# A change to a kernel

A Trainium2 kernel in raw Bass. Each change is traced through the code before it is run; then its result is given, and at the end why.

## The inputs

From the reference program:

~~~python
D_MODEL = 2048
BATCH = 1
SEQ = 256
DEPTH = 2
D_MIX = D_MODEL
ATTN_HEAD_DIM = 64
ATTN_Q_HEADS = (D_MIX // 2) // ATTN_HEAD_DIM
ATTN_KV_HEADS = ATTN_Q_HEADS // 8
ATTN_Q_WIDTH = ATTN_Q_HEADS * ATTN_HEAD_DIM
ATTN_KV_WIDTH = ATTN_KV_HEADS * ATTN_HEAD_DIM
WINDOW = 128
ATTN_BLOCK = WINDOW
ROPE_THETA = 10000.0
HGRN_HEAD_DIM = 128
HGRN_HEADS = (D_MIX // 4) // HGRN_HEAD_DIM
HGRN_WIDTH = HGRN_HEADS * HGRN_HEAD_DIM
MLSTM_HEAD_DIM = 128
MLSTM_HEADS = (D_MIX // 4) // MLSTM_HEAD_DIM
MLSTM_WIDTH = MLSTM_HEADS * MLSTM_HEAD_DIM
MLSTM_CONV = 4
CHUNK = 64
IN_SIZES = (ATTN_Q_WIDTH, ATTN_KV_WIDTH, ATTN_KV_WIDTH,
            HGRN_WIDTH, HGRN_WIDTH, HGRN_WIDTH, HGRN_WIDTH,
            2 * MLSTM_WIDTH, MLSTM_WIDTH, MLSTM_WIDTH, MLSTM_HEADS, MLSTM_HEADS)
IN_DIM = sum(IN_SIZES)
MIX_OUT = ATTN_Q_WIDTH + HGRN_WIDTH + MLSTM_WIDTH
PEER_HEADS = 8
PEER_NKEYS = 128
PEER_EXPERTS = PEER_NKEYS * PEER_NKEYS
PEER_TOPK = 16
PEER_KEY_DIM = 256
TINY = 1e-30
def setup_inputs(seed: int = 0) -> dict:
    key = jax.random.key(seed)
    ks = jax.random.split(key, 17)
    def nrm(k, shape, scale):
        return jax.random.normal(k, shape, jnp.float32) * scale
    return {
        'x': nrm(ks[0], (BATCH, SEQ, D_MODEL), 1.0),
        'norm_mix': 1.0 + nrm(ks[1], (DEPTH, D_MODEL), 0.02),
        'w_in': nrm(ks[2], (DEPTH, D_MODEL, IN_DIM), D_MODEL ** -0.5),
        'w_out': nrm(ks[3], (DEPTH, MIX_OUT, D_MODEL), MIX_OUT ** -0.5),
        'attn_sinks': nrm(ks[4], (DEPTH, ATTN_Q_HEADS), 0.5),
        'hgrn_lb_logits': nrm(ks[5], (DEPTH, HGRN_WIDTH), 0.5),
        'hgrn_out_norm': 1.0 + nrm(ks[6], (DEPTH, HGRN_WIDTH), 0.02),
        'mlstm_conv': nrm(ks[7], (DEPTH, MLSTM_CONV, 2 * MLSTM_WIDTH), MLSTM_CONV ** -0.5),
        'mlstm_i_bias': nrm(ks[8], (DEPTH, MLSTM_HEADS), 0.1),
        'mlstm_f_bias': jnp.linspace(3.0, 6.0, MLSTM_HEADS, dtype=jnp.float32)[None, :]
                        + nrm(ks[9], (DEPTH, MLSTM_HEADS), 0.1),
        'norm_ffn': 1.0 + nrm(ks[10], (DEPTH, D_MODEL), 0.02),
        'peer_query': nrm(ks[11], (DEPTH, D_MODEL, PEER_HEADS * PEER_KEY_DIM), D_MODEL ** -0.5),
        'peer_sub_keys': nrm(ks[12], (DEPTH, 2, PEER_HEADS, PEER_NKEYS, PEER_KEY_DIM // 2),
                             (PEER_KEY_DIM // 2) ** -0.5),
        'peer_u': nrm(ks[13], (DEPTH, PEER_EXPERTS, D_MODEL), D_MODEL ** -0.5),
        'peer_v': nrm(ks[14], (DEPTH, PEER_EXPERTS, D_MODEL), PEER_TOPK ** -0.5),
        'norm_final': 1.0 + nrm(ks[15], (D_MODEL,), 0.02),
    }
def setup_inputs(seed=0):
    import zlib
    import numpy as np
    out = dict(_drawn_inputs(seed))
    spreads = {}
    factors = {'attn_sinks': 4.618,
     'hgrn_out_norm': 3.004,
     'mlstm_i_bias': 22.761,
     'norm_final': 7.534,
     'norm_ffn': 2.808}
    for name, (base, spread) in spreads.items():
        noise = np.random.default_rng([zlib.crc32(name.encode()), seed]).standard_normal(out[name].shape)
        drawn = base * np.exp(spread * noise) if base else spread * noise
        out[name] = jnp.asarray(drawn.astype(out[name].dtype))
    for name, factor in factors.items():
        out[name] = (out[name] * factor).astype(out[name].dtype)
    return out
~~~

## The kernel

This version passes the check below. Parts that the changes do not touch are left out, as marked.

~~~python
from contextlib import ExitStack
import numpy as np
import concourse.bass as bass
from concourse import mybir
ALU = mybir.AluOpType
ACT = mybir.ActivationFunctionType
F32 = mybir.dt.float32
F32R = mybir.dt.float32r
U32 = mybir.dt.uint32
I32 = mybir.dt.int32
AX_X = mybir.AxisListType.X
P = 128
SEQ, D, DEPTH = 256, 2048, 2
NB = SEQ // P
NC = D // P
# ... lines 16 to 19 left out
HEADS, NKEYS, TOPK = 8, 128, 16
# ... lines 21 to 28 left out
NO = D // 512
QC = NC // 4
# ... lines 31 to 40 left out
GROUPS = HEADS * NB
PICKS = HEADS * TOPK
URING, VRING, TILES = 6, 6, 4
SUMMED = 24
EARLY = 16
EARLY_RING = 2
DIAGS = 4
U_ROWS, V_ROWS = GROUPS * TOPK, GROUPS * TOPK
U_SLOT = [len(range(i, U_ROWS, URING)) for i in range(URING)]
# ... lines 50 to 56 stand in the diff
QUERY_AFTER = (0, 0, 0, 0, 16, 22, 28, 34, 48, 54, 60, 66)
CONST = {}
_at = 0
for _name, _n in (("ident", P), ("iota", NKEYS), ("causal", P), ("levels", NL * P), ("window", 2 * P), ("cos", NB * 32),
# ... lines 61 to 64 left out
KEPT = P + NKEYS
# ... lines 66 to 88 left out
    def __init__(self, sem, per_layer, start=0):
        self.sem, self.per_layer, self.start = sem, per_layer, start
    def upto(self, layer, n):
        return layer * self.per_layer + (n + self.start)
def trunk(nc, x, norm_mix, w_in, w_out, attn_sinks, hgrn_lb_logits, hgrn_out_norm, mlstm_conv, mlstm_i_bias,
          mlstm_f_bias, norm_ffn, peer_query, peer_sub_keys, peer_u, peer_v, norm_final, consts, out):
    with ExitStack() as ctx:
        def sb(name, shape, dt=F32):
            return ctx.enter_context(nc.sbuf_tensor(name, shape, dt))
        def signal(name, per_layer, start=0):
            return Signal(ctx.enter_context(nc.semaphore(name)), per_layer, start)
        cst = sb("cst", [P, KEPT + QC * 512])
        xs = sb("xs", [P, NB, D])
        hn = sb("hn", [P, NB, D])
# ... lines 103 to 115 left out
        gain = sb("gain", [P, D])
        work = sb("work", [P, 4 * NC * 256])
        PS = ctx.enter_context(nc.psum_tensor("PS", [P, 8, 512], F32))
# ... lines 119 to 125 left out
        qp_odd = sb("qp_odd", [P, 2 * SEQ])
# ... lines 127 to 130 left out
        ssq = sb("ssq", [P, NB, NO])
        rms = sb("rms", [P, NB])
        rstd = sb("rstd", [P, NB])
# ... lines 134 to 144 left out
        pre = sb("pre", [P, NB, PICKS])
        def const(name):
            a, b = CONST[name]
            return cst[:, a:b]
        ident = const("ident")
# ... lines 150 to 183 left out
        i12 = picks[:, 2 * PICKS:2 * PICKS + 2 * NB * PICKS].rearrange("p (b s k) -> p b s k", b=NB, s=2)
# ... lines 185 to 193 left out
        hot = cst[:, KEPT:KEPT + 4 * BATCH * NKEYS].rearrange("p (r w u n) -> p r w u n", r=2, w=2, u=BATCH)
        turned_picks = qp_odd[:, 0:3 * P].rearrange("p (w t) -> p w t", w=3)
# ... lines 196 to 229 left out
            return raw_loaded[p % RAWS].sem, raw_loaded[p % RAWS].upto(l, 16 * loads)
        def width(p):
# ... lines 232 to 237 stand in the diff
        consts_loaded = signal("consts_loaded", 16)
        x_loaded = [signal(f"x_loaded{b}", 0) for b in range(NB)]
        gain_loaded = signal("gain_loaded", 2 * 16)
# ... lines 241 to 250 left out
        wq_loaded = {name: signal(f"wq_{name}_loaded", 16 * QUERY_BUFFERS.count(name)) for name in ("raw0", "early", "raw2", "hi0", "lo0", "hi1", "lo1")}
# ... lines 252 to 259 stand in the diff
        normed = signal("normed", 2 + NO)
        slab_ready = signal("slab_ready", NO - 1)
        turned = signal("turned", 8 + 4 + 8)
        turned_dve = signal("turned_dve", 3 * 8)
        turned_act = signal("turned_act", 3 * 8)
# ... lines 265 to 312 left out
        first_natural = signal("first_natural", NB)
# ... lines 314 to 332 left out
        v_free = signal("v_free", V_ROWS - SUMMED)
# ... lines 334 to 339 stand in the diff
        picks_taken = signal("picks_taken", NB)
        hot0_ready = signal("hot0_ready", NHOT)
        hot1_ready = signal("hot1_ready", NHOT)
        built = signal("built", 2 * NHOT)
        evicted = signal("evicted", 2 * NHOT)
        tile_loaded = [signal(f"tile_loaded{i}", TILE_SLOT[i] * 16) for i in range(TILES)]
        tiles_used = signal("tiles_used", NKEYS, start=1)
        early_used = signal("early_used", EARLY)
        dense_done = signal("dense_done", 1)
# ... lines 349 to 358 left out
        def _(sp):
            sp.dma_start(lb_rows, hgrn_lb_logits.rearrange("l (h p) -> (l h) p", p=P)).then_inc(const_loaded.sem, 16)
            sp.dma_start(cst[:, 0:KEPT], consts[:, 0:KEPT]).then_inc(const_loaded.sem, 16)
            sp.dma_start(xs[:, 0, :], x[0, 0:P, :]).then_inc(x_loaded[0].sem, 16)
            def load_piece(l, p):
# ... lines 364 to 368 left out
                src = layer_of(mat, l)[:, q * QC * P:(q + 1) * QC * P, :].rearrange("a (c p) n -> p (a c) n", p=P)
                m = n if j != KV else 2 * P
                sp.dma_start(dst[:, :, 0:m], src[:, :, c0:c0 + m]).then_inc(second_loaded.sem if p == 1 else raw_loaded[p % RAWS].sem, 16)
                if j == KV:
                    g = COLS["gates"]
                    sp.dma_start(dst[:, :, m:n], src[:, :, g:g + 2 * NH]).then_inc(raw_loaded[p % RAWS].sem, 16)
            for l in range(DEPTH):
                if l == 0:
                    stop_until(sp, "sp", idx_ready.sem, idx_ready.upto(l, 0))
                    sp.dma_start(gain[:].unsqueeze(1), layer_of(norm_mix, l).partition_broadcast(P)).then_inc(gain_loaded.sem, 16)
                if l == 0:
                    sp.dma_start(xs[:, 1, :], x[0, P:2 * P, :]).then_inc(x_loaded[1].sem, 16)
# ... lines 381 to 400 left out
                sp.dma_start(ffn_gain.unsqueeze(1), layer_of(norm_ffn, l).partition_broadcast(P)).then_inc(gain_loaded.sem, 16)
# ... lines 402 to 414 left out
                def tile_into(slot, i):
                    sp.dma_start(vtile[slot].unsqueeze(1), peer_v[l:l + 1, i * NKEYS:(i + 1) * NKEYS, 0:DENSE].rearrange("a p n -> p a n")
                                 ).then_inc(tile_loaded[slot].sem, 16)
                def load_early(i):
                    if i >= EARLY_RING:
                        stop_until(sp, "sp", early_used.sem, early_used.upto(l, i - EARLY_RING + 1))
                    tile_into(i % EARLY_RING, i)
                def load_tile(i):
                    if i >= TILES:
# ... lines 424 to 430 stand in the diff
                stop_until(sp, "sp", pieces_used.sem, pieces_used.upto(l, PIECES))
# ... lines 432 to 444 left out
                sp.dma_start(gain[:].unsqueeze(1), next_gain.partition_broadcast(P)).then_inc(gain_loaded.sem, 16)
                stop_until(sp, "sp", dotted.sem, dotted.upto(l, 2))
# ... lines 447 to 456 left out
            for b, n, part in ((0, 2, slice(0, D)), (1, 4, slice(0, D // 2)), (1, 6, slice(D // 2, D))):
                sp.wait_ge(normed.sem, normed.upto(DEPTH, n))
                sp.dma_start(out[0, b * P:(b + 1) * P, part], hn[:, b, part]).then_inc(stored.sem, 16)
            sp.wait_ge(stored.sem, 16 * 3)
        @block.tensor
        def _(pe):
            for s in (pieces_used, query_done, keyed, tiles_used):
                pe.sem_inc(s.sem, s.start)
            pe.wait_ge(const_loaded.sem, 32)
            pe.transpose(PS[:, 7, 0:DEPTH * NH], lb_rows, ident[0:DEPTH * NH, 0:DEPTH * NH]).then_inc(setup_turned.sem, 1)
# ... lines 467 to 480 stand in the diff
                for i, (a, b) in enumerate(((0, 0), (0, 1), (1, 0))):
                    mm = pe.matmul(dst, left[a], right[b], start=(first and i == 0), stop=(last and i == 2))
                return mm
            def project(l, p):
# ... lines 485 to 490 left out
                for i in range(QC):
                    c = QC * q + i
                    first, last = c == 0, c == NC - 1
# ... lines 494 to 502 left out
            for l in range(DEPTH):
                def nothing():
                    pass
                def conv_weights():
                    stop_until(pe, "pe", small_loaded.sem, small_loaded.upto(l, 4 * 16))
                    pe.transpose(PS[:, 7, 0:CONV * 2 * NH], conv_rows[:], ident[0:CONV * 2 * NH, 0:CONV * 2 * NH]).then_inc(conv_turned.sem, 1)
# ... lines 509 to 647 left out
                def turn_mixed(g):
                    pe.wait_ge(mixed.sem, mixed.upto(l, g - 1))
                    for b in range(NB):
                        if g > 2:
                            pe.wait_ge(turned_dve.sem, turned_dve.upto(l, 8 + NB * (g - 1) + b + 1))
# ... lines 653 to 661 left out
                pe.wait_ge(turned_dve.sem, turned_dve.upto(l, 8))
# ... lines 663 to 673 left out
                def turn_slab(g):
# ... lines 675 to 677 left out
                    for b in range(NB):
                        if g > 0:
                            pe.wait_ge(turned_dve.sem, turned_dve.upto(l, 16 + NB * (g - 1) + b + 1))
                        turn_block(g, b)
                def turn_last(b):
                    pe.wait_ge(last_ready.sem, last_ready.upto(l, b + 1))
                    pe.wait_ge(turned_dve.sem, turned_dve.upto(l, 16 + NB * (NO - 1)))
                    turn_block(NO - 1, b)
                pe.wait_ge(drained.sem, drained.upto(l, NS - 1))
                for p in range(IN_PIECES, PIECES):
# ... lines 688 to 692 left out
                    if o == 0:
                        pe.wait_ge(turned_dve.sem, turned_dve.upto(l, 8 + NB * (p % 4 + 1)))
# ... lines 695 to 704 left out
                ht = [m[:].bitcast(F32R) for m in hT]
                q_out = PS[:, 6:8, :].rearrange("p b (m t) -> p (b m) t", m=2)
                first_w = [[m[s][:].rearrange("p (c n) -> p c n", c=NC // 2).bitcast(F32R) for m in (hi, lo)] for s in range(2)]
# ... lines 708 to 714 stand in the diff
                    pe.wait_ge(first_natural.sem, first_natural.upto(l, b + 1))
                    for s in range(2):
                        t = pe.transpose(PS[:, 6, s * SEQ + b * P:s * SEQ + (b + 1) * P],
                                         qp_odd[:, (2 * b + s) * P:(2 * b + s + 1) * P], ident)
# ... lines 719 to 753 left out
                def key_scores(h):
# ... lines 755 to 757 left out
                    for b in range(NB):
                        for s in range(2):
                            mm = pe.matmul(PS[:, 5 - 5 * b, s * P:(s + 1) * P],
                                           qpT[h % 2][:, s * SEQ + b * P:s * SEQ + (b + 1) * P],
                                           keysT[:, s * HEADS + h, :], start=True, stop=True)
                    mm.then_inc(keyed.sem, 1)
                def turn_picks(b):
# ... lines 765 to 771 stand in the diff
                    m = b * NHOT + n
                    if b == 0:
                        pe.wait_ge(hot0_ready.sem, hot0_ready.upto(l, n + 1))
                    else:
                        pe.wait_ge(hot1_ready.sem, hot1_ready.upto(l, n + 1))
# ... lines 777 to 782 left out
                def sum_row(r):
                    pe.wait_ge(diag_ready.sem, diag_ready.upto(l, r + 1))
                    pe.wait_ge(v_loaded[r % VRING].sem, v_loaded[r % VRING].upto(l, 16 * (r // VRING + 1)))
                    for o in range(2):
# ... lines 787 to 796 stand in the diff
                    pe.wait_ge(tile_loaded[s].sem, tile_loaded[s].upto(l, 16 * (i // EARLY_RING + 1)))
                def tile_landed(i):
                    s = i % TILES
                    before = EARLY // EARLY_RING if s < EARLY_RING else 0
                    pe.wait_ge(tile_loaded[s].sem, tile_loaded[s].upto(l, 16 * (before + i // TILES + 1)))
                every, quarter = ((0, 0), (0, 1), (1, 0)), NC // 4
                pe.wait_ge(wq_lo_ready.sem, wq_lo_ready.upto(l, 1))
                pe.wait_ge(turned_dve.sem, turned_dve.upto(l, 16 + NB * (NO - 1)))
# ... lines 805 to 809 left out
                pe.wait_ge(turned_act.sem, turned_act.upto(l, 16 + NB * (NO - 1) + 1))
# ... lines 811 to 813 left out
                pe.wait_ge(turned_dve.sem, turned_dve.upto(l, 16 + NB * (NO - 1) + 1))
                first_block(0, range(3 * quarter, NC), ((1, 0),)).then_inc(first_done.sem, 1)
# ... lines 816 to 819 left out
                first_block(1, range(2, NC // 2), every).then_inc(query_done.sem, 1)
                pe.wait_ge(turned_dve.sem, turned_dve.upto(l, 16 + NB * NO))
                first_block(1, range(NC // 2, NC), every).then_inc(query_done.sem, 1)
# ... lines 823 to 833 left out
                for n in range(NHOT):
                    build(0, n)
                    if n < SUMMED:
                        sum_row(n)
# ... lines 838 to 858 stand in the diff
        @block.scalar
        def _(act):
# ... lines 861 to 867 stand in the diff
            def round_piece(l, p):
# ... lines 869 to 871 left out
                elif p == 0:
                    act.wait_ge(tiles_used.sem, tiles_used.upto(l, 0) if l == 0 else tiles_used.upto(l - 1, 48))
# ... lines 874 to 880 left out
            act.activation(hn[:, 0, :], xs[:, 0, :], ACT.Square, accum_out=ss[:, 0:1]).then_inc(sumsq_ready.sem, 1)
# ... lines 882 to 885 left out
            act.activation(hn[:, 1, :], xs[:, 1, :], ACT.Square, accum_out=ss[:, 1:2]).then_inc(sumsq_ready.sem, 1)
# ... lines 887 to 891 left out
            for l in range(DEPTH):
# ... lines 893 to 897 left out
                def drain(j):
                    round_to(4 * j + 6)
                    act.wait_ge(pieces_used.sem, pieces_used.upto(l, 4 * (j + 1)))
                    name = SLABS[j][0]
                    p = pair(j)
                    pt = p.rearrange("p b (m t) -> p (b m) t", m=2)
                    if name == "fh":
                        act.activation(cum, pt, ACT.Sigmoid)
                        a = act.activation(kk, pt, ACT.Sigmoid, scale=-1.0)
                    elif name == "qh":
                        a = act.activation(silq, pt, ACT.Silu)
                    elif name in ("qa0", "qa1"):
                        c = 512 * int(name[2])
                        a = act.activation(qraw[:, :, c:c + 512], p, ACT.Copy)
                    elif name == "kv":
                        act.activation(gnat[:], p[:, :, 256:256 + 2 * NH], ACT.Copy)
                        a = act.activation(kvraw, p[:, :, 0:256], ACT.Copy)
                    elif name in ("qkm0", "qkm1"):
                        m = 4 * int(name[3])
                        a = act.activation(cin[:, m:m + 4, :], pt, ACT.Copy)
                    elif name == "ih":
                        a = act.activation(vh, p, ACT.Copy)
                    elif name == "vm":
                        a = act.activation(vaug[:, :, :, 0:P], p.rearrange("p b (h n) -> p b h n", h=NH), ACT.Copy)
                    elif name == "gh":
                        a = act.activation(gsilu, p, ACT.Silu)
                    else:
                        a = act.activation(om_sig, p, ACT.Sigmoid)
                    a.then_inc(drained.sem, 1)
# ... lines 927 to 936 left out
                def batch_exps(n):
# ... lines 938 to 942 left out
                    for i in range(nh):
                        h = h0 + i
                        a = act.activation(pr[:, i, :], pr[:, i, :], ACT.Exp, bias=nmx[:, b, h:h + 1], scale=DH ** -0.5,
                                           accum_out=rowsum[:, b, h:h + 1])
# ... lines 947 to 949 left out
                    act.activation(probsT, bank(4, 2), ACT.Copy).then_inc(probs_taken.sem, 1)
# ... lines 951 to 972 left out
                act.activation(kT.rearrange("p k t -> p (k t)"), bank(4), ACT.Copy).then_inc(qk_taken_act.sem, 1)
# ... lines 974 to 990 left out
                def take_mixed(g):
# ... lines 992 to 994 left out
                    for b in range(NB):
                        if g < 2:
                            act.activation(hT[0][:, 4 * g:4 * g + 4, b * P:(b + 1) * P].bitcast(F32R),
                                           hn[:, b, 512 * g:512 * (g + 1)].rearrange("p (c t) -> p c t", c=4), ACT.Copy
                                           ).then_inc(turned_act.sem, 1)
# ... lines 1000 to 1003 left out
                act.activation(osq.rearrange("p b h n -> p (b h n)"), bank(4, 2), ACT.Square).then_inc(hgrn_sq.sem, 1)
# ... lines 1005 to 1019 left out
                def round_first(j):
# ... lines 1021 to 1027 left out
                    act.activation(hi[s][:].rearrange("p (c n) -> p c n", c=NC // 2).bitcast(F32R),
                                   first_raw[r][:, s * NC // 2:(s + 1) * NC // 2, :], ACT.Copy).then_inc(wq_hi_ready.sem, 1)
                def square_block(o, b):
                    return act.activation(squares[:, b, o * 512:(o + 1) * 512], xs[:, b, o * 512:(o + 1) * 512], ACT.Square,
                                          accum_out=ssq[:, b, o:o + 1])
# ... lines 1033 to 1036 left out
                def take_block(g, b):
                    act.wait_ge(turned.sem, turned.upto(l, 12 + NB * g + b + 1))
                    act.activation(hT[0][:, 4 * g:4 * g + 4, b * P:(b + 1) * P].bitcast(F32R),
                                   bank(slab_bank(g, b)).rearrange("p (c t) -> p c t", c=4), ACT.Copy).then_inc(turned_act.sem, 1)
                def take_slab(g):
                    act.wait_ge(pieces_used.sem, pieces_used.upto(l, PIECES - 3 + g))
# ... lines 1043 to 1049 stand in the diff
                    act.activation(q, t, ACT.Copy).then_inc(first_taken.sem, 1)
                act.activation(rms[:], ones[:, 0:NB], ACT.Sqrt)
                for o in range(NO - 1):
# ... lines 1053 to 1069 left out
                square_block(NO - 1, 1).then_inc(sumsq_ready.sem, 1)
# ... lines 1071 to 1077 left out
                def take_odd():
                    act.wait_ge(query_done.sem, query_done.upto(l, 4))
                    act.activation(qpT[1], bank(7), ACT.Copy).then_inc(query_taken.sem, 1)
                def take_query(h):
# ... lines 1082 to 1085 left out
                    act.activation(qpT[h % 2], bank(6 + h % 2), ACT.Copy).then_inc(query_taken.sem, 1)
                def keep_scores(h):
                    if h == 0:
                        act.wait_ge(first_keyed.sem, first_keyed.upto(l, 2))
                        act.wait_ge(wq_lo_ready.sem, wq_lo_ready.upto(l, 4))
# ... lines 1091 to 1096 stand in the diff
                def gelu(b):
                    act.wait_ge(dotted.sem, dotted.upto(l, b + 1))
                    act.activation(pre[:, b, :], pre[:, b, :], ACT.Gelu, scale=rstd[:, b:b + 1]).then_inc(gelued.sem, 1)
                def take_picks(b):
                    act.wait_ge(picks_turned.sem, picks_turned.upto(l, b + 1))
                    if b == 0:
                        act.activation(turned_picks[:, 0, :], PS[:, 7, 0:P], ACT.Copy)
                        act.activation(turned_picks[:, 1:3, :], PS[:, 7, P:3 * P].rearrange("p (w t) -> p w t", w=2), ACT.Copy, scale=-1.0)
                        act.drain().then_inc(picks_taken.sem, 1)
                    else:
                        act.activation(turned_picks, PS[:, 7, 0:3 * P].rearrange("p (w t) -> p w t", w=3), ACT.Copy
                                       ).then_inc(picks_taken.sem, 1)
# ... lines 1109 to 1115 stand in the diff
                    act.drain()
                    both = hot[:, n % 2].rearrange("p w u n -> p (w u n)")
                    act.activation(both, both, ACT.Relu, bias=1.0, scale=-1.0)
                    act.drain()
                    for u in range(BATCH):
# ... lines 1121 to 1123 left out
                def diagonal(r):
                    if r >= DIAGS:
                        act.wait_ge(v_summed.sem, v_summed.upto(l, r - DIAGS + 1))
                    act.activation(diag[:, r % DIAGS, :], ident, ACT.Copy, scale=pre[:, 0, r:r + 1]).then_inc(diag_ready.sem, 1)
                def evict(b, n):
# ... lines 1129 to 1139 stand in the diff
                    keep_scores(2 * i + 1)
                    take_query(2 * i + 2)
                    keep_scores(2 * i + 2)
                    take_query(2 * i + 3)
# ... lines 1144 to 1149 stand in the diff
                for n in range(1, NHOT):
                    make_hot(n)
                    evict(0, n - 1)
                    if n < SUMMED:
# ... lines 1154 to 1160 left out
                for n in range(NHOT):
                    evict(1, n)
                act.activation(rms[:], ones[:, 0:NB], ACT.Sqrt)
# ... lines 1164 to 1182 stand in the diff
            experts = peer_u.rearrange("l e d -> (l e) d")
            halves_v = peer_v.rearrange("l e (c n) -> (l e c) n", c=2)
            for l in range(DEPTH):
                def fetch_u(r):
                    b, k = r // PICKS, r % PICKS
# ... lines 1188 to 1201 left out
                def fetch_v(r):
# ... lines 1203 to 1205 left out
                    if r >= VRING + SUMMED:
                        stop_until(pool, "pool", v_free.sem, v_free.upto(l, r - VRING - SUMMED + 1))
# ... lines 1208 to 1225 left out
        def _(dve):
            def bc(ap, shape):
                return ap.to_broadcast(shape)
# ... lines 1229 to 1259 left out
            def variance(b, stage):
                dve.wait_ge(sumsq_ready.sem, stage)
                cols = slice(b, b + 1)
                dve.tensor_reduce(ss[:, cols], ssq[:, cols, 0:2], AX_X, ALU.add)
                dve.drain()
                dve.tensor_scalar(ss[:, cols], ss[:, cols], 1.0 / D, EPS, ALU.mult, ALU.add).then_inc(var_ready.sem, 1)
            def invert(b, stage):
                cols = slice(0, NB) if b is None else slice(b, b + 1)
# ... lines 1268 to 1285 stand in the diff
            def split_piece(l, p):
# ... lines 1287 to 1289 left out
                dve.tensor_tensor(lo[p % LOS][:, 0:width(p)].bitcast(F32R), landing(p)[:, 0:width(p)], hi[p % HIS][:, 0:width(p)],
                                  ALU.subtract).then_inc(lo_ready.sem, 1)
            def first_variance(b):
                dve.wait_ge(sumsq_ready.sem, b + 1)
# ... lines 1294 to 1304 stand in the diff
            for l in range(DEPTH):
# ... lines 1306 to 1389 left out
                for i in range(NL + 1):
# ... lines 1391 to 1398 left out
                    if i == NL - 1:
                        dve.wait_ge(drained.sem, drained.upto(l, 3))
                        dve.tensor_tensor(gnat[:], gnat[:], bc(gate_bias[:], [P, NB, 2 * NH]), ALU.add).then_inc(gates_nat.sem, 1)
# ... lines 1402 to 1565 left out
                def take_mixed(g):
                    for b in range(NB):
                        if g < 2:
                            hi_part, lo_part = (h[:, 4 * g:4 * g + 4, b * P:(b + 1) * P] for h in hT)
# ... lines 1570 to 1593 left out
                def split_first(j):
# ... lines 1595 to 1598 left out
                    lo_part, hi_part = (m[s][:].rearrange("p (c n) -> p c n", c=NC // 2) for m in (lo, hi))
# ... lines 1600 to 1614 left out
                def take_block(g, b):
                    hi_part, lo_part = (h[:, 4 * g:4 * g + 4, b * P:(b + 1) * P] for h in hT)
                    dve.wait_ge(turned_act.sem, turned_act.upto(l, 16 + NB * g + b + 1))
                    dve.tensor_tensor(lo_part.bitcast(F32R), bank(slab_bank(g, b)).rearrange("p (c t) -> p c t", c=4), hi_part,
                                      ALU.subtract).then_inc(turned_dve.sem, 1)
# ... lines 1620 to 1637 left out
                def mean_square():
                    dve.wait_ge(sumsq_ready.sem, sumsq_ready.upto(l, 1))
                    dve.tensor_reduce(ss[:], ssq[:], AX_X, ALU.add)
                    dve.drain()
                    dve.tensor_scalar(ss[:], ss[:], 1.0 / D, EPS, ALU.mult, ALU.add).then_inc(var_ready.sem, 1)
# ... lines 1643 to 1652 left out
                def top_keys(g, s):
                    b, h = g // HEADS, g % HEADS
                    source = PS[:, 5, s * P:(s + 1) * P] if b == 0 else scores1[:, h, s * P:(s + 1) * P]
# ... lines 1656 to 1683 left out
                def choose_halves(g, ks=slice(0, TOPK)):
# ... lines 1685 to 1691 left out
                    k4 = [P, 2, n, TOPK]
# ... lines 1693 to 1706 left out
                def choose_early():
# ... lines 1708 to 1714 left out
                    dve.wait_ge(sumsq_ready.sem, sumsq_ready.upto(l, 1))
# ... lines 1716 to 1727 left out
                def dots(g, ks):
                    b = g // HEADS
                    for k in ks:
# ... lines 1731 to 1737 stand in the diff
                    choose_first(g + 1)
                    dots(g, [k + 1])
# ... lines 1740 to 1763 left out
                def finish_dots(b):
                    dve.drain().then_inc(dotted.sem, 1)
                    dve.tensor_scalar(idx[:, b, :], pair_id, layer_base[:, 1:2], 2.0, ALU.add, ALU.mult)
                    dve.drain().then_inc(vidx_ready.sem, 1)
                def activate(b):
                    dve.wait_ge(gelued.sem, gelued.upto(l, b + 1))
                    dve.tensor_tensor(pre[:, b, :], pre[:, b, :], tops[:, b, :], ALU.mult)
                    dve.drain().then_inc(act_ready.sem, 1)
# ... lines 1772 to 1783 stand in the diff
                    x = xs[:, b, DENSE:D]
                    dve.scalar_tensor_tensor(out=x, in0=vrow[r % VRING], scalar=pre[:, b, k:k + 1], in1=x, op0=ALU.mult, op1=ALU.add)
                    d = dve.drain()
                    d.then_inc(v_free.sem, 1)
                    if k == PICKS - 1:
                        dve.drain().then_inc(upper_final.sem, 1)
# ... lines 1790 to 1818 left out
                dve.wait_ge(v_summed.sem, v_summed.upto(l, SUMMED))
                dve.tensor_tensor(xs[:, 0, DENSE:D], xs[:, 0, DENSE:D], bank(4, 2), ALU.add)
                dve.drain()
                add_row(SUMMED)
                dve.wait_ge(picks_taken.sem, picks_taken.upto(l, 2))
                for n in range(NHOT):
# ... lines 1825 to 1852 stand in the diff
def kernel(**inputs):
# ... lines 1854 to 1868 left out
~~~

## The check

Each version is built for the chip and then run in the instruction-level simulator with its race detector on. The run must end, and the outputs must be finite and agree with the reference within bounds. A version can fail by a data race, a semaphore race, a deadlock, NaN or inf, wrong values, a read of memory that it has not written, or a refusal by the build. The simulator fills memory that was never written with NaN and refuses most reads of bytes that still belong to an earlier tile. The race detector takes semaphore waits and drains, with what follows from them, as order. Queue order serves between TensorE's matmuls and transposes, except in the row-tile case below; on another engine it does not order a compute instruction's write after an earlier compute instruction's read, whatever the distance. It also counts as data races, when nothing orders them, two engines on one PSUM bank and 32-partition quadrant, reads included; two matmuls from different row tiles of one tiling mode into one bank and quadrant; and two Pool instructions in which different Q7 cores both read or both write the same 16 partitions, the cores being counted from each operand's start partition. A wait on an engine's compute instruction covers its earlier compute instructions. Most reads of SBUF or PSUM bytes last written under another tensor's name are refused, padding included.

## Change 1, to the kernel above

~~~diff
--- before.py
+++ after.py
@@ -50,7 +50,8 @@
 V_SLOT = [len(range(i, V_ROWS, VRING)) for i in range(VRING)]
 TILE_SLOT = [len(range(i, NKEYS, TILES)) + (EARLY // EARLY_RING if i < EARLY_RING else 0) for i in range(TILES)]
 DENSE = D // 2
-TAIL = 4
+TAIL = 6
+TILE_ORDER = [*range(EARLY - TAIL), *range(EARLY, NKEYS), *range(EARLY - TAIL, EARLY)]
 BATCH = 4
 NHOT = P // BATCH
 QUERY_BUFFERS = ("raw0", "early", "raw2", "hi0", "lo0", "hi1", "lo1", "raw0", "raw2", "hi0", "lo0", "hi1")
@@ -232,6 +233,8 @@
             return QC * (SLABS[p // 4][2] if p < IN_PIECES else 512)
         def mix_tile(f):
             return f % 4, f // 4
+        def mix_bank(f):
+            return 4 + f if f < 4 else f - 4
         def bank(i, n=1):
             return PS[:, i:i + n, :].rearrange("p b n -> p (b n)")
         const_loaded = signal("const_loaded", 0)
@@ -252,8 +255,7 @@
         wq_hi_ready = signal("wq_hi_ready", QP)
         wq_lo_ready = signal("wq_lo_ready", QP, start=1)
         keys_loaded = signal("keys_loaded", 16)
-        x0_final = signal("x0_final", 1)
-        x1_final = signal("x1_final", 1)
+        lower_kept = signal("lower_kept", NB)
         sumsq_ready = signal("sumsq_ready", 3, start=NB)
         var_ready = signal("var_ready", 3, start=NB)
         std_ready = signal("std_ready", 3, start=NB)
@@ -334,6 +336,7 @@
         v_summed = signal("v_summed", SUMMED)
         diag_ready = signal("diag_ready", SUMMED)
         dotted = signal("dotted", NB)
+        h_kept = signal("h_kept", NB)
         gelued = signal("gelued", NB)
         act_ready = signal("act_ready", NB)
         picks_turned = signal("picks_turned", NB)
@@ -424,7 +427,7 @@
                         stop_until(sp, "sp", tiles_used.sem, tiles_used.upto(l, i - TILES + 1))
                     elif i < EARLY_RING:
                         stop_until(sp, "sp", early_used.sem, early_used.upto(l, EARLY - EARLY_RING + i + 1))
-                    tile_into(i % TILES, i)
+                    tile_into(i % TILES, TILE_ORDER[i])
                 load_query(QP + 1)
                 stop_until(sp, "sp", lo_ready.sem, lo_ready.upto(l, PIECES - 1))
                 load_query(QP)
@@ -467,14 +470,14 @@
             def transposed(f, src, g, b):
                 for i in range(4):
                     c = 4 * g + i
-                    t = pe.transpose(PS[:, 4 + f % 4, i * P:(i + 1) * P], src[:, b, c * P:(c + 1) * P], ident)
+                    t = pe.transpose(PS[:, mix_bank(f), i * P:(i + 1) * P], src[:, b, c * P:(c + 1) * P], ident)
                 t.then_inc(turned.sem, 1)
             def turn_mix(l, f):
                 g, b = mix_tile(f)
                 if l > 0 and f == 0:
                     pe.wait_ge(sumsq_ready.sem, sumsq_ready.upto(l - 1, 2))
-                if b == 1:
-                    pe.wait_ge(turned_dve.sem, turned_dve.upto(l, f - 3))
+                if l > 0 and f == 4:
+                    pe.wait_ge(lower_kept.sem, lower_kept.upto(l - 1, NB))
                 pe.wait_ge(normed.sem, normed.upto(l, g // 2 + 1 if b == 0 else 3 + g))
                 transposed(f, hn, g, b)
             def products(dst, left, right, first, last):
@@ -708,7 +711,7 @@
                 def first_block(b, cs, parts):
                     for c in cs:
                         for x, y in parts:
-                            mm = pe.matmul(PS[:, 2 + b, 0:256], ht[x][:, c, b * P:(b + 1) * P], first_w[c // (NC // 2)][y][:, c % (NC // 2), :],
+                            mm = pe.matmul(PS[:, 6 + b, 0:256], ht[x][:, c, b * P:(b + 1) * P], first_w[c // (NC // 2)][y][:, c % (NC // 2), :],
                                            start=(c == 0 and (x, y) == (0, 0)), stop=(c == NC - 1 and (x, y) == (1, 0)))
                     return mm
                 def turn_first(b):
@@ -765,7 +768,7 @@
                     pe.wait_ge(act_ready.sem, act_ready.upto(l, b + 1))
                     if b == 1:
                         pe.wait_ge(evicted.sem, evicted.upto(l, NHOT))
-                    for w, m in enumerate((pre[:, b, :], i12[:, b, 1, :], i12[:, b, 0, :])):
+                    for w, m in enumerate((pre[:, b, :], i12[:, b, 0, :], i12[:, b, 1, :])):
                         t = pe.transpose(PS[:, 7, w * P:(w + 1) * P], m, ident)
                     t.then_inc(picks_turned.sem, 1)
                 def build(b, n):
@@ -787,10 +790,13 @@
                         mm = pe.matmul(PS[:, 4 + o, :], diag[:, r % DIAGS, :], vrow[r % VRING][:, o * 512:(o + 1) * 512],
                                        start=(r == 0), stop=(r == SUMMED - 1))
                     mm.then_inc(v_summed.sem, 1)
+                def begin(b):
+                    for o in range(2):
+                        pe.matmul(PS[:, 2 * b + o, :], ident, xs[:, b, o * 512:(o + 1) * 512], start=True, stop=False)
                 def dense(i, b, slot):
                     for o in range(2):
                         mm = pe.matmul(PS[:, 2 * b + o, :], A[b][:, i, :], vtile[slot][:, o * 512:(o + 1) * 512],
-                                       start=(i == 0), stop=(i == NKEYS - 1))
+                                       start=False, stop=(i == (NKEYS - 1 if b == 0 else EARLY - 1)))
                     return mm
                 def early_landed(i):
                     s = i % EARLY_RING
@@ -838,21 +844,20 @@
                 turn_picks(1)
                 for n in range(NHOT):
                     build(1, n)
+                    if n == 0:
+                        begin(0)
                     if n % 2 == 1:
                         early_landed(n // 2)
                         dense(n // 2, 0, n // 2 % EARLY_RING).then_inc(early_used.sem, 1)
                 pe.wait_ge(evicted.sem, evicted.upto(l, 2 * NHOT))
-                for i in range(NKEYS - TAIL):
-                    tile_landed(i)
+                begin(1)
+                for n, i in enumerate(TILE_ORDER):
+                    tile_landed(n)
                     if i >= EARLY:
-                        dense(i, 0, i % TILES)
-                    dense(i, 1, i % TILES).then_inc(tiles_used.sem, 1)
-                for i in range(NKEYS - TAIL, NKEYS):
-                    tile_landed(i)
-                    mm = dense(i, 0, i % TILES)
-                mm.then_inc(dense_done.sem, 1)
-                for i in range(NKEYS - TAIL, NKEYS):
-                    dense(i, 1, i % TILES).then_inc(tiles_used.sem, 1)
+                        mm = dense(i, 0, n % TILES)
+                    if i == NKEYS - 1:
+                        mm.then_inc(dense_done.sem, 1)
+                    dense(i, 1, n % TILES).then_inc(tiles_used.sem, 1)
                 if l + 1 < DEPTH:
                     for f in range(4):
                         turn_mix(l + 1, f)
@@ -861,7 +866,7 @@
             def take_tile(n, f, g, b):
                 act.wait_ge(turned.sem, n + 1)
                 act.activation(hT[0][:, 4 * g:4 * g + 4, b * P:(b + 1) * P].bitcast(F32R),
-                               bank(4 + f % 4).rearrange("p (c t) -> p c t", c=4), ACT.Copy).then_inc(turned_act.sem, 1)
+                               bank(mix_bank(f)).rearrange("p (c t) -> p c t", c=4), ACT.Copy).then_inc(turned_act.sem, 1)
             def take_mix(l, fs):
                 for f in fs:
                     take_tile(turned.upto(l, f), f, *mix_tile(f))
@@ -1043,7 +1048,7 @@
                     for b in range(NB):
                         take_block(g, b)
                 def take_natural(b):
-                    act.activation(qp_odd[:, b * SEQ:(b + 1) * SEQ], PS[:, 2 + b, 0:SEQ], ACT.Copy).then_inc(first_natural.sem, 1)
+                    act.activation(qp_odd[:, b * SEQ:(b + 1) * SEQ], PS[:, 6 + b, 0:SEQ], ACT.Copy).then_inc(first_natural.sem, 1)
                 def take_first(b):
                     act.wait_ge(first_turned.sem, first_turned.upto(l, b + 1))
                     q, t = (x.rearrange("p (s t) -> p s t", s=2)[:, :, b * P:(b + 1) * P] for x in (qpT[0], bank(6)))
@@ -1091,6 +1096,12 @@
                     else:
                         act.wait_ge(keyed.sem, keyed.upto(l, h))
                     act.activation(scores1[:, h, :], PS[:, 0, 0:2 * P], ACT.Copy).then_inc(scores_kept.sem, 1)
+                def keep_h(b):
+                    if b == 0:
+                        act.wait_ge(turned_dve.sem, turned_dve.upto(l, 16 + NB * NO))
+                    else:
+                        act.wait_ge(dotted.sem, dotted.upto(l, 1))
+                    act.activation(bank(1 - b, 4), hn[:, b, :], ACT.Copy).then_inc(h_kept.sem, 1)
                 def gate_exp(b):
                     act.wait_ge(tops_ready.sem, tops_ready.upto(l, b + 1))
                     act.activation(tops[:, b, :], tops[:, b, :], ACT.Exp, scale=rstd[:, b:b + 1]).then_inc(gate_exped.sem, 1)
@@ -1109,7 +1120,7 @@
                 def make_hot(n):
                     if n >= 2:
                         act.wait_ge(built.sem, built.upto(l, n - 1))
-                    for w, source in ((0, 1), (1, 2)):
+                    for w, source in ((0, 2), (1, 1)):
                         for u in range(BATCH):
                             t = BATCH * n + u
                             act.activation(hot[:, n % 2, w, u, :], const("iota"), ACT.Abs, bias=turned_picks[:, source, t:t + 1])
@@ -1129,11 +1140,13 @@
                     act.wait_ge(built.sem, built.upto(l, b * NHOT + n + 1))
                     act.activation(A[b][:, :, BATCH * n:BATCH * (n + 1)], PS[:, 6 + n % 2, :].rearrange("p (u i) -> p i u", u=BATCH), ACT.Copy
                                    ).then_inc(evicted.sem, 1)
-                def square_part(b, a, n, k):
+                def square_part(b, source, k):
                     act.drain()
-                    spare = hn[:, 1, a:a + n] if b == 1 else PS[:, 4:6, :].rearrange("p r n -> p (r n)")[:, 0:n]
-                    return act.activation(spare, xs[:, b, a:a + n], ACT.Square,
-                                          accum_out=ssq[:, b, k:k + 1])
+                    spare = hn[:, 1, 0:DENSE] if b == 1 else bank(4, 2)
+                    return act.activation(spare, source, ACT.Square, accum_out=ssq[:, b, k:k + 1])
+                def keep_lower(b):
+                    act.activation(xs[:, b, 0:DENSE], bank(2 * b, 2), ACT.Copy).then_inc(lower_kept.sem, 1)
+                keep_h(0)
                 take_odd()
                 keep_scores(0)
                 for i in range(HEADS // 2 - 1):
@@ -1144,6 +1157,7 @@
                 keep_scores(HEADS - 1)
                 gate_exp(0)
                 gelu(0)
+                keep_h(1)
                 take_picks(0)
                 make_hot(0)
                 diagonal(0)
@@ -1164,19 +1178,27 @@
                 if l + 1 < DEPTH:
                     round_piece(l + 1, 0)
                 act.wait_ge(upper_final.sem, upper_final.upto(l, 1))
-                square_part(0, DENSE, DENSE, 0)
-                act.wait_ge(x0_final.sem, x0_final.upto(l, 1))
-                square_part(0, 0, DENSE, 1).then_inc(sumsq_ready.sem, 1)
+                square_part(0, xs[:, 0, DENSE:D], 0)
+                act.wait_ge(dense_done.sem, dense_done.upto(l, 1))
+                square_part(0, bank(0, 2), 1).then_inc(sumsq_ready.sem, 1)
                 act.wait_ge(var_ready.sem, var_ready.upto(l, 2))
                 act.activation(rms[:, 0:1], ss[:, 0:1], ACT.Sqrt).then_inc(std_ready.sem, 1)
-                act.wait_ge(x1_final.sem, x1_final.upto(l, 1))
-                square_part(1, 0, DENSE, 0)
+                if l + 1 < DEPTH:
+                    keep_lower(0)
+                act.wait_ge(tiles_used.sem, tiles_used.upto(l, NKEYS))
+                square_part(1, bank(2, 2), 0)
+                if l + 1 < DEPTH:
+                    keep_lower(1)
+                    take_mix(l + 1, range(2))
+                    for f in (2, 3):
+                        act.wait_ge(v_free.sem, v_free.upto(l, V_ROWS - SUMMED - 5 + f))
+                        take_mix(l + 1, [f])
                 act.wait_ge(upper_final.sem, upper_final.upto(l, 2))
-                square_part(1, DENSE, DENSE, 1).then_inc(sumsq_ready.sem, 1)
+                square_part(1, xs[:, 1, DENSE:D], 1).then_inc(sumsq_ready.sem, 1)
                 act.wait_ge(var_ready.sem, var_ready.upto(l, 3))
                 act.activation(rms[:, 1:2], ss[:, 1:2], ACT.Sqrt).then_inc(std_ready.sem, 1)
                 if l + 1 < DEPTH:
-                    take_mix(l + 1, range(8))
+                    take_mix(l + 1, range(4, 8))
                     round_piece(l + 1, 1)
         @block.gpsimd
         def _(pool):
@@ -1268,18 +1290,19 @@
                 dve.wait_ge(std_ready.sem, stage)
                 dve.reciprocal(rstd[:, cols], rms[:, cols])
                 dve.drain()
-            def normalise(l, b):
+            def normalise(l, b, lower):
                 dve.wait_ge(gain_loaded.sem, gain_loaded.upto(l, 16))
                 n = D // 2 if b == 0 else 512
                 for a in range(0, D, n):
-                    dve.scalar_tensor_tensor(out=hn[:, b, a:a + n], in0=xs[:, b, a:a + n], scalar=rstd[:, b:b + 1], in1=gain[:, a:a + n],
+                    x = xs[:, b, a:a + n] if a >= DENSE or lower is None else lower[:, a:a + n]
+                    dve.scalar_tensor_tensor(out=hn[:, b, a:a + n], in0=x, scalar=rstd[:, b:b + 1], in1=gain[:, a:a + n],
                                              op0=ALU.mult, op1=ALU.mult).then_inc(normed.sem, 1)
                 if b == 1:
                     dve.drain().then_inc(gain_used.sem, 1)
             def take_tile(n, f, g, b):
                 hi_part, lo_part = (h[:, 4 * g:4 * g + 4, b * P:(b + 1) * P] for h in hT)
                 dve.wait_ge(turned_act.sem, n + 1)
-                dve.tensor_tensor(lo_part.bitcast(F32R), bank(4 + f % 4).rearrange("p (c t) -> p c t", c=4), hi_part, ALU.subtract).then_inc(turned_dve.sem, 1)
+                dve.tensor_tensor(lo_part.bitcast(F32R), bank(mix_bank(f)).rearrange("p (c t) -> p c t", c=4), hi_part, ALU.subtract).then_inc(turned_dve.sem, 1)
             def take_mix(l, fs):
                 for f in fs:
                     take_tile(turned_act.upto(l, f), f, *mix_tile(f))
@@ -1294,11 +1317,11 @@
                 dve.tensor_scalar(ss[:, b:b + 1], ss[:, b:b + 1], 1.0 / D, EPS, ALU.mult, ALU.add).then_inc(var_ready.sem, 1)
             first_variance(0)
             invert(0, 1)
-            normalise(0, 0)
+            normalise(0, 0, None)
             take_mix(0, range(2))
             first_variance(1)
             invert(1, 2)
-            normalise(0, 1)
+            normalise(0, 1, None)
             take_mix(0, range(2, 4))
             split_piece(0, 0)
             take_mix(0, range(4, 8))
@@ -1731,7 +1754,11 @@
                         r = g * TOPK + k
                         u = urow[r % URING]
                         dve.wait_ge(u_loaded[r % URING].sem, u_loaded[r % URING].upto(l, 16 * (r // URING + 1)))
-                        dve.tensor_tensor_reduce(u, u, hn[:, b, :], 1.0, 0.0, ALU.mult, ALU.add,
+                        first = r % PICKS < 4
+                        if r % PICKS == 4:
+                            dve.wait_ge(h_kept.sem, h_kept.upto(l, b + 1))
+                        h = hn[:, b, :] if first else bank(1 - b, 4)
+                        dve.tensor_tensor_reduce(u, u, h, 1.0, 0.0, ALU.mult, ALU.add,
                                                  pre[:, b, r % PICKS:r % PICKS + 1]).then_inc(u_free.sem, 1)
                 def dots_between(g, k):
                     dots(g, [k])
@@ -1772,12 +1799,13 @@
                 def make_hot(n):
                     dve.wait_ge(built.sem, built.upto(l, NHOT + n - 1))
                     ts = slice(BATCH * n, BATCH * (n + 1))
-                    k4 = [P, 2, BATCH, NKEYS]
-                    dve.tensor_tensor(hot[:, n % 2], bc(const("iota").unsqueeze(1).unsqueeze(1), k4),
-                                      bc(turned_picks[:, 1:3, ts].unsqueeze(3), k4), ALU.is_equal)
-                    dve.drain()
-                    dve.tensor_tensor(hot[:, n % 2, 1], hot[:, n % 2, 1], bc(turned_picks[:, 0, ts].unsqueeze(2), [P, BATCH, NKEYS]), ALU.mult
-                                      ).then_inc(hot1_ready.sem, 1)
+                    dve.tensor_tensor(hot[:, n % 2, 0], bc(const("iota").unsqueeze(1), [P, BATCH, NKEYS]),
+                                      bc(turned_picks[:, 2, ts].unsqueeze(2), [P, BATCH, NKEYS]), ALU.is_equal)
+                    for u in range(BATCH):
+                        t = BATCH * n + u
+                        d = dve.tensor_scalar(hot[:, n % 2, 1, u, :], const("iota"), turned_picks[:, 1, t:t + 1], turned_picks[:, 0, t:t + 1],
+                                              ALU.is_equal, ALU.mult)
+                    d.then_inc(hot1_ready.sem, 1)
                 def add_row(r):
                     b, k = r // PICKS, r % PICKS
                     dve.wait_ge(v_loaded[r % VRING].sem, v_loaded[r % VRING].upto(l, 16 * (r // VRING + 1)))
@@ -1825,28 +1853,23 @@
                     make_hot(n)
                     if n % 2 == 1:
                         add_row(SUMMED + n // 2 + 1)
-                for r in range(SUMMED + NHOT // 2 + 1, V_ROWS - 6):
+                for r in range(SUMMED + NHOT // 2 + 1, V_ROWS - 4):
                     add_row(r)
                     if l + 1 < DEPTH and r == V_ROWS - 48:
                         split_piece(l + 1, 0)
                 dve.tensor_scalar(layer_base[:], layer_base[:], float(EXPERTS), None, ALU.add)
-                dve.wait_ge(dense_done.sem, dense_done.upto(l, 1))
-                dve.tensor_tensor(xs[:, 0, 0:DENSE], xs[:, 0, 0:DENSE], bank(0, 2), ALU.add)
-                dve.drain().then_inc(x0_final.sem, 1)
-                add_row(V_ROWS - 6)
-                add_row(V_ROWS - 5)
                 variance(0, sumsq_ready.upto(l, 2))
-                dve.wait_ge(tiles_used.sem, tiles_used.upto(l, NKEYS))
-                dve.tensor_tensor(xs[:, 1, 0:DENSE], xs[:, 1, 0:DENSE], bank(2, 2), ALU.add).then_inc(x1_final.sem, 1)
                 invert(0, std_ready.upto(l, 2))
-                normalise(l + 1, 0)
+                normalise(l + 1, 0, bank(0, 2))
                 for r in range(V_ROWS - 4, V_ROWS):
                     add_row(r)
+                if l + 1 < DEPTH:
+                    take_mix(l + 1, range(2))
                 variance(1, sumsq_ready.upto(l, 3))
                 invert(1, std_ready.upto(l, 3))
-                normalise(l + 1, 1)
+                normalise(l + 1, 1, bank(2, 2))
                 if l + 1 < DEPTH:
-                    take_mix(l + 1, range(8))
+                    take_mix(l + 1, range(2, 8))
                     split_piece(l + 1, 1)
 _INS = ["x", "norm_mix", "w_in", "w_out", "attn_sinks", "hgrn_lb_logits", "hgrn_out_norm", "mlstm_conv", "mlstm_i_bias",
         "mlstm_f_bias", "norm_ffn", "peer_query", "peer_sub_keys", "peer_u", "peer_v", "norm_final"]
~~~

### Trace

**1. Hunks.**
- `TAIL` becomes 6. `TILE_ORDER` = 0..9, 16..127, 10..15.
- `mix_bank(f)`: f 0..3 go to banks 4..7, f 4..7 to banks 0..3.
- `x0_final` and `x1_final` are dropped; `lower_kept` and `h_kept` are added.
- SP loads `TILE_ORDER[i]`.
- `transposed` uses `mix_bank`. `turn_mix` loses the `turned_dve` wait and gains a `lower_kept` wait.
- `first_block` output moves from banks 2+b to 6+b.
- `turn_picks` swaps the two `i12` halves.
- `begin(b)` seeds banks 2b, 2b+1 with `xs`; `dense` always has `start=False`; the dense loop is reordered.
- ACT `take_tile` uses `mix_bank`; `take_natural` reads bank 6+b.
- `keep_h` copies `hn[:, b]` into `bank(1 - b, 4)`.
- ACT `make_hot` swaps its sources.
- `square_part` takes a source; `keep_lower` copies banks to `xs`; the ACT tail is reordered.
- DVE: `normalise` reads banks 0..3, `take_tile` uses `mix_bank`, `dots` reads the PSUM copy of `hn`, `make_hot` is rewritten, the two tail adds are removed.

**2. Tile ring.** `TILE_ORDER` has 10 + 112 + 6 = 128 entries. SP puts entry n in slot n % 4, and PE calls `tile_landed(n)` and uses slot n % 4: n=0 is i=0, n=10 is i=16 in slot 2, n=121 is i=127, n=127 is i=15. `tiles_used` still gains one per n. `dense_done` fires at n=121. Block 1 stops at i=15, its last matmul. Slot reuse is held by `tiles_used.upto(l, i - TILES + 1)`, which counts positions.

**3. Picks.** `turned_picks[:, 1]` now holds `i12` half 0 and `[:, 2]` half 1. Before, ACT gave `hot` w=0 source 1 (half 1) and w=1 source 2 (half 0). Now w=0 takes source 2 (half 1) and w=1 source 1 (half 0), the same content. DVE writes w=0 from index 2 and w=1 from index 1 times index 0, which matches. Both pointer scalars are fp32 from `qp_odd`. The five DVE writes are disjoint and the last carries `hot1_ready`.

**4. `first_block` in banks 6, 7.** Does `turn_first(0)` overwrite bank 6 before it is read? It waits on `first_natural.upto(l, 1)`, raised by `take_natural(0)`, the reader of bank 6. Bank 7 is later the source of `take_odd`; the lines ordering its query write after `take_natural(1)` are left out.

**5. `keep_h(0)`, banks 1..4.** It waits for `turned_dve` at 16 + 2·4 = 24, the last `take_block`, so the slab banks have been read. `key_scores` writes `PS[:, 5 - 5 * b]`, banks 5 and 0, and queries use 6 and 7, none in 1..4. DVE `dots` for b=0 reads `hn` at r=0..3, waits for `h_kept.upto(l, 1)` at r=4, then reads banks 1..4. That is one PSUM input of 2048 fp32, which is legal. At r=128..131 it reads `hn[:, 1]`, and at r=132 it waits for `h_kept` 2.

**6. `keep_h(1)`, banks 0..3.** It overwrites banks 1..3 after `dotted.upto(l, 1)`, a DVE drain behind all block-0 dots. Does it also overwrite bank 0 under ACT's own read in `keep_scores(7)`? ACT queue order alone would not serve. `top_keys` reads bank 5 for b=0, and `key_scores(h+1)` must follow `scores_kept`, but those waits are left out. A chain from `keep_scores(7)` to `dotted` 1 is therefore not shown. `gate_exp(0)` and `gelu(0)` contain no drain. This stays open.

**7. Bank 4 and `sum_row`.** `sum_row(0)` waits for `diag_ready` 1 from `diagonal(0)`, issued after `gelu(0)` waited on `dotted` 1. The block-0 reads of bank 4 precede the write.

**8. `begin(0)` against block-1 dots in banks 0..3.** `turn_picks(1)` waits on `act_ready.upto(l, 2)`, which follows `gelued` 2 and `dotted` 2, so the dots are complete. `begin` has `start=True` over each whole 512-column bank, and later matmuls accumulate. The Trainium skill, "PSUM — Partial Sum Buffer", names an identity matmul with `first_mm` as the safe way to seed. ACT's earlier writes do not touch the bits. `begin(1)` comes later in PE order.

**9. Tail, banks 0 and 1.** ACT order: `square_part(0, bank(0, 2), 1)` incrementing `sumsq_ready`, a wait on `var_ready`, the Sqrt incrementing `std_ready`, then for l=0 `keep_lower(0)`:
`act.activation(xs[:, b, 0:DENSE], bank(2 * b, 2), ACT.Copy)`, a read of banks 0 and 1.
DVE order: `variance(0)`, `invert(0, std_ready.upto(l, 2))`, then `normalise(l + 1, 0, bank(0, 2))`. With n=1024 and a=0, x is `lower[:, 0:1024]`, also a read of banks 0 and 1 on all 128 partitions.

Does anything order these two reads? DVE's waits before that instruction are `sumsq_ready`, `std_ready` and `gain_loaded`. The `std_ready` wait covers the Sqrt and earlier ACT work; `keep_lower(0)` is issued after the Sqrt, so it is not covered. The only printed wait on `lower_kept` is PE's in `turn_mix` at f=4. In the other direction, ACT reaches `keep_lower(0)` after `var_ready`, raised before `normalise`, and waits on no `normed` value first. `gain_loaded` comes from an SP load issued ahead of SP's `dotted` 2 wait. The Trainium skill, "PSUM — Partial Sum Buffer", states that a ScalarE read and a VectorE read of one bank and quadrant collide, and the check counts such a pair as a data race. Both instructions are released by the same Sqrt and are unordered in layer 0.

**10. Banks 2 and 3.** `keep_lower(1)` precedes the block-1 Sqrt on ACT, and `normalise(l + 1, 1, bank(2, 2))` follows `std_ready.upto(l, 3)`, which covers it. PE's `begin(1)` read of `xs[:, 1]` is covered by ACT's `tiles_used.upto(l, NKEYS)` wait.

**11. `turn_mix` f=4..7 into banks 0..3.** It waits on `lower_kept` 2 and on `normed` 3+g. At f=4, `normed` 3 covers DVE's earlier reads of banks 0 and 1. Bank 2 (f=6) waits for `normed` 5, past the block-1 reads at a=0 and a=512, which are counts 3 and 4. At l=0 the banks are first used. At f=0, bank 4 follows the spare write through `sumsq_ready.upto(l - 1, 2)`.

**12. Deadlock.** ACT `take_mix(l+1, 0..1)` needs `normed` 1 from `normalise(0)`, available before the last four `add_row`. The `v_free` targets are 232 − 5 + 2 = 229 and 230, rows r=252 and 253 (count r − 23), issued after `normalise(0)`. DVE's `take_mix(range(2))` precedes `variance(1)`, and ACT's matching copies need nothing later. ACT f=2,3 need `turned` but no DVE take. PE f=4 needs `normed` 3, which follows `std_ready` 3, issued before ACT's `take_mix(4..8)`. No cycle appears. Those `v_free` waits also place ACT's reads of banks 6 and 7 after `normalise(0)`, which touches neither.

**13. Weighing.** The pair in step 9 is unordered on every schedule: ACT `keep_lower(0)` and DVE `normalise(1, 0, bank(0, 2))` both read banks 0 and 1 at the end of layer 0. The open point of step 6, an ACT write after an ACT read of bank 0, would come earlier and is of the same class. The forecast is a data race by PSUM bank conflict.

Verdict before the run: it fails with a data race (chance of passing: 6 in 100).

### Result

The version failed with a data race.

~~~text
PsumBankConflict: PSUM bank conflict (core 0): DVE READ(PS) and the earlier Activation READ(PS) both use PSUM bank 0, partitions 0-31, and nothing orders them: the earlier instruction is Activation instruction #723 and engine DVE is only synchronized with Activation instructions through #722.
Prior Instruction I-10851 : ACT Activation out=[dt.float32@xs_set:[[4096, 128], [1, 1024]]] in=[dt.float32@PS_set:[[4096, 128], [1, 1024]], 0, 1, 0] func=ActivationFunctionType.Copy  update:S[lower_kept]++1
Current Instruction I-20053 : DVE TensorScalarPtr wait:S[gain_loaded]>=48 out=[dt.float32@hn_set:[[4096, 128], [1, 1024]]] in=[dt.float32@PS_set:[[4096, 128], [1, 1024]], dt.float32@rstd_set:[[2, 128], [1, 1]], dt.float32@gain_set:[[2048, 128], [1, 1024]]] op0=AluOpType.mult reverse0=False op1=AluOpType.mult reverse1=False apply_transpose=False is_tensor_scalar_addr=False is_scalar_tensor_tensor=True is_tensor_tensor_scan=False negate_second_output=False  update:S[normed]++1
~~~

## Trying a fix

Step 9 found it: Activation #723 is `keep_lower(0)`, copying bank 0 to `xs`, the DVE read is `normalise(1, 0, bank(0, 2))`, and #722 is the Sqrt. A repair needs one order; an ACT wait on the first `normed` count suits, as only layer 0 has `keep_lower`.

~~~diff
--- before.py
+++ after.py
@@ -1185,4 +1185,5 @@
                 act.activation(rms[:, 0:1], ss[:, 0:1], ACT.Sqrt).then_inc(std_ready.sem, 1)
                 if l + 1 < DEPTH:
+                    act.wait_ge(normed.sem, normed.upto(l + 1, 1))
                     keep_lower(0)
                 act.wait_ge(tiles_used.sem, tiles_used.upto(l, NKEYS))
~~~

Count 1 of layer 1, semaphore value 7, is the only block-0 part that reads banks 0 and 1, so `keep_lower(0)` then follows it. DVE needs only `std_ready` 2, issued earlier, and a gain load, so no cycle shows. Block 1 is already ordered through `std_ready` 3. The run passed step 6 in layer 0. The risk left is the rest of layer 0's tail, layer 1 and the numbers, none yet reached by a run. Chance of passing: 80 in 100.

The patched version passed the check.

The run ends without the reported conflict and with outputs within bounds, which bears out the forecast; the patched version was not run on a chip. The wait cures the fault and adds one order, giving up the overlap of ScalarE's copy and all its later work with VectorE's first read. A conditional VectorE wait on `lower_kept` before `normalise` would be another place. No run tested the other hunks alone.

## Why change 1 failed

The deciding rule is in the Trainium skill, "PSUM — Partial Sum Buffer": two engines on one bank and 32-partition quadrant collide, read against read included. Before the change `normalise` read `xs` in SBUF, and only VectorE read banks 0 and 1 at this point. A chip would be harmed when the reads overlap: that page reports a collision error and wrong data for colliding readers (not run).

The trace in hindsight. Step 9 decided it, and step 12's closing remark about the `v_free` waits holds.

Steps 4 and 6 rested on left-out lines. Step 6's open doubt, `keep_h(1)` writing bank 0 after the read in `keep_scores`, is unchanged in the patched version and the checker reports nothing there, so some order exists that the trace did not show; likely it lies in left-out waits. The same holds for bank 7 in step 4. The patched version also ends, which agrees with step 12. The pass settles these for the simulator only.

To carry over. When a change moves a VectorE operand from SBUF to a PSUM bank that ScalarE also reads, list every ScalarE access to that bank and 32-partition quadrant issued after the instruction that VectorE waits on; each must be ordered in one direction, by a wait or by what follows from waits, reads included; one wait ahead of the first of them also holds the later ones in ScalarE's queue.
